# Transformer layers with dilated, cross, gated-linear, latent and neighbourhood attention

A Trainium2 kernel in raw Bass, and a series of changes to it. Each change is traced through the code, then its result is given.

The program is written once as five instruction lists, one `Queue` per engine; each call adds an operation together with the semaphore tokens it must wait for, and `emit` turns these into waits and increments. Weights stream from HBM through the `WF` slots in the order of `plan`, and projections run as three matmuls over high and low F32R parts (`product`) that accumulate in one PSUM bank. Score, projection and statistics results use the six `PS` banks, attention outputs the two `PO` banks, and a `Ring` slot is reused only after the tokens given to `release`. Attention puts queries on partitions and keys on columns, adds a bias tile where a unit has one, takes a softmax with its maximum, transposes the weights on the TensorEngine and multiplies by the values. Where the bias tile is read from HBM with overlapping rows, queries are stored in reversed order inside each tile of 128 and the outputs are turned back by the copy that leaves PSUM.

## The inputs

The reference program's inputs, by name, type and shape:

~~~text
x: float32 [1, 256, 1024]
mem: float32 [1, 256, 1024]
w_in: float32 [1, 1024, 3072]
g_mix: float32 [1, 1024]
g_out_dil: float32 [1, 512]
g_out_moba: float32 [1, 512]
w_out: float32 [1, 1024, 1024]
rel_bias: float32 [16, 32]
g_cross: float32 [1, 1024]
g_mem: float32 [1, 1024]
w_q_mem: float32 [1, 1024, 1024]
w_kv_mem: float32 [1, 1024, 2048]
w_o_mem: float32 [1, 1024, 1024]
g_ffn: float32 [1, 1024]
w_gate: float32 [1, 1024, 2816]
w_up: float32 [1, 1024, 2816]
conv_w: float32 [1, 3, 2816]
conv_b: float32 [1, 2816]
w_down: float32 [1, 2816, 1024]
g_final: float32 [1024]
c_2: float32 [1, 1024]
ctx_2: float32 [1, 256, 1024]
c_ctx_2: float32 [1024]
ada_w_2: float32 [2, 1024, 9216]
ada_b_2: float32 [2, 9216]
ffn1_w_in_2: float32 [2, 1024, 5632]
ffn1_w_out_2: float32 [2, 2816, 1024]
ffn2_w_in_2: float32 [2, 1024, 5632]
ffn2_w_out_2: float32 [2, 2816, 1024]
even_w_in_2: float32 [1, 1024, 2144]
gla_wg2_f_2: float32 [1, 16, 256]
gla_bg_f_2: float32 [1, 256]
gla_wg2_b_2: float32 [1, 16, 256]
gla_bg_b_2: float32 [1, 256]
gla_norm_g_2: float32 [1, 128]
mla_q_norm_g_2: float32 [1, 384]
mla_kv_norm_g_2: float32 [1, 128]
mla_w_uq_2: float32 [1, 384, 768]
mla_w_ukv_2: float32 [1, 128, 1024]
even_w_out_2: float32 [1, 1024, 1024]
na_w_in_2: float32 [1, 1024, 3072]
na_rpb_2: float32 [1, 16, 15, 31]
na_w_out_2: float32 [1, 1024, 1024]
~~~

## The kernel

This version passes the check below. Parts that the changes do not touch are left out, as marked.

~~~python
from contextlib import ExitStack
import numpy as np
import concourse.bass as bass
from concourse import mybir
F32 = mybir.dt.float32
F32R = mybir.dt.float32r
U32 = mybir.dt.uint32
ALU = mybir.AluOpType
ACT = mybir.ActivationFunctionType
AX = mybir.AxisListType
P = 128
D = 1024
KT = 8
S = 256
T2 = 512
DFF = 2816
HALF = 11
EPS = 1e-6
NEG = -1e30
ALPHA = 4.0 ** 0.25
SLOT = 2048
ADA_W = 9216
GLA_LEVELS = [2, 4, 8, 16, 32, 64, 128]
def rel_bucket(n):
    n = np.maximum(n, 0)
    nf = np.maximum(n, 1).astype(np.float32)
    large = 16 + (np.log(nf / np.float32(16)) / np.float32(np.log(128.0)) * np.float32(16)).astype(np.int32)
    return np.where(n < 16, n, np.minimum(large, 31))
CONSTS = {}
def const_layout():
    at, out = 0, {}
    for name, n in (("ident", 128), ("ones", 128), ("gmask", 1024), ("namask", 64), ("rope_c", 256), ("rope_s", 256),
                    ("eps", 1), ("one", 1)):
        out[name] = (at, n)
        at += n
    return out, at
def const_array():
    lay, n = const_layout()
    c = np.zeros((P, n), np.float32)
    def put(name, a):
        o, w = lay[name]
        c[:a.shape[0], o:o + w] = a
    put("ident", np.eye(P, dtype=np.float32))
    put("ones", np.ones((P, P), np.float32))
    i = np.arange(P)
    masks = [np.eye(P, dtype=bool)]
    for b in GLA_LEVELS:
        masks.append((i[:, None] // b == i[None, :] // b) & (i[:, None] // (b // 2) != i[None, :] // (b // 2)))
    put("gmask", np.concatenate(masks, 1).astype(np.float32))
    col = np.arange(64)
    start = np.clip(col - 8, 0, 48)
    win = (col[None, :] >= start[:, None]) & (col[None, :] < start[:, None] + 16)
    put("namask", np.tile(np.where(win, 0.0, NEG).astype(np.float32)[::-1], (2, 1)))
    t = np.arange(S)
    inv = (10000.0 ** (-np.arange(16, dtype=np.float32) / np.float32(16))).astype(np.float32)
    ang = np.concatenate([(t // 64).astype(np.float32)[:, None] * inv, (t % 64).astype(np.float32)[:, None] * inv], 1)
    cos, sin = np.cos(ang).T.astype(np.float32), np.sin(ang).T.astype(np.float32)
    put("rope_c", np.tile(np.concatenate([cos, cos]), (2, 1)))
    put("rope_s", np.tile(np.concatenate([-sin, sin]), (2, 1)))
    put("eps", np.full((P, 1), EPS, np.float32))
    put("one", np.ones((P, 1), np.float32))
    return c
def bucket_array():
    k = np.arange(512)
    d = 255 - k
    z = np.zeros((32, 1024), np.float32)
    b = rel_bucket(d)
    z[b, k] = 1.0
    count = ((d >= 0) & (d <= 128)).astype(int) + ((d >= 0) & (d % 4 == 0)) + ((d >= 0) & (d % 16 == 0))
    z[0:8, 512:] = np.where(count > 0, np.log(np.maximum(count, 1)), NEG)
    z[8:16, 512:] = np.where(d >= 0, 0.0, NEG)
    return z
VECS = [("g_mix", 8), ("g_out", 8), ("g_cross", 8), ("g_mem", 8), ("g_ffn", 8), ("g_final", 8), ("cw0", 22), ("cw1", 22),
        ("cw2", 22), ("cb", 22), ("ada_b0", 72), ("ada_b1", 72), ("c", 8), ("c_ctx", 8), ("bg_f", 2), ("bg_b", 2),
        ("gla_g", 1), ("q_g", 3), ("kv_g", 1), ("relb", 16), ("wg_f", 256), ("wg_b", 256)]
def vec_layout():
    at, out = 0, {}
    for name, n in VECS:
        out[name] = (at, n)
        at += n
    return out, at
def rng(a, n):
    return np.arange(a, a + n)
def eo(a):
    return np.concatenate([a + np.arange(0, 64, 2), a + np.arange(1, 64, 2)])
def oe(a):
    return np.concatenate([a + np.arange(1, 64, 2), a + np.arange(0, 64, 2)])
def plan():
    out = []
    k8 = list(range(8))
    def wide(name, mat, n, base=0):
        for c in range(0, n, 256):
            out.append((name, k8, [(mat, rng(base + c, 256))]))
    def ffn(name, gate, up, off, down):
        for h in range(2):
            for j in range(HALF * h, HALF * h + HALF):
                out.append((name + "_gu", k8, [(gate, rng(P * j, P)), (up, rng(off + P * j, P))]))
            for n in range(KT):
                out.append((name + "_dn", list(range(HALF * h, HALF * h + HALF)), [(down, rng(P * n, P))]))
# ... lines 100 to 107 left out
    for l in range(2):
        wide(f"ada{l}", f"ada{l}", ADA_W)
        ffn(f"f1{l}", f"f1i{l}", f"f1i{l}", DFF, f"f1o{l}")
        if l == 0:
# ... lines 112 to 123 left out
            for c in range(4):
                out.append(("eout", [4, 5, 6, 7, 0, 1, 2, 3], [("eout", rng(256 * c, 256))]))
        else:
            wide("n_q", "na", 1024, 0)
            wide("n_k", "na", 1024, 1024)
# ... lines 129 to 132 left out
def chunk_floats(c):
    return len(c[1]) * sum(len(x) for _, x in c[2])
class Queue:
    def __init__(self, sem):
        self.sem, self.n, self.ops, self.seen = sem, 0, [], {}
    def waits(self, w):
        need = {}
        for x in flat(w):
            if x[1] > max(self.seen.get(x[0], (0, None))[0], need.get(x[0], (0, None))[0]):
                need[x[0]] = (x[1], x[2])
        self.seen.update(need)
        return [(v[1], v[0]) for v in need.values()]
    def __call__(self, fn, *w, inc=True):
        tok = None
        if inc:
            self.n += 1
            tok = (self.sem[0], self.n, self.sem[1])
        self.ops.append((self.waits(w), fn, (self.sem[1], 1) if inc else None))
        return tok
    def dma(self, fn, tok, *w):
        self.ops.append((self.waits(w), fn, (tok[2], 16)))
        return tok
    def wait(self, *w):
        self.ops.append((self.waits(w), None, None))
    def last(self):
        return (self.sem[0], self.n, self.sem[1])
    def emit(self, eng):
        for w, fn, inc in self.ops:
            for s, v in w:
                eng.wait_ge(s, v)
            if fn is not None:
                ins = fn(eng)
                if inc is not None:
                    ins.then_inc(*inc)
def flat(w):
    for x in w:
        if x is None:
            continue
        if isinstance(x, list):
            yield from flat(x)
        else:
            yield x
class Slot:
    def __init__(self, ap):
        self.ap, self.full, self.free, self.busy = ap, [], [], False
class Ring:
    def __init__(self, aps):
        self.slots, self.i = [Slot(a) for a in aps], 0
    def take(self):
        s = next(x for x in self.slots[self.i:] + self.slots[:self.i] if not x.busy)
        self.i = (self.slots.index(s) + 1) % len(self.slots)
        s.busy = True
        return s
def release(slot, *toks):
    slot.free, slot.busy = list(toks), False
def build(nc, a_x, a_mem, a_ctx, a_const, a_bucket, a_vec, a_rpb, a_w, a_out, stop=None):
    ctx = ExitStack()
    with ctx:
        program(nc, ctx, a_x, a_mem, a_ctx, a_const, a_bucket, a_vec, a_rpb, a_w, a_out, stop)
def program(nc, ctx, a_x, a_mem, a_ctx, a_const, a_bucket, a_vec, a_rpb, a_w, a_out, stop):
    PLAN = plan()
    starts = np.cumsum([0] + [P * chunk_floats(c) for c in PLAN])
    CL, CN = const_layout()
    VL, VN = vec_layout()
    def sb(name, n, dt=F32):
        return ctx.enter_context(nc.sbuf_tensor(name, [P, n], dt))
    sems = [0]
    def sem(name):
        sems[0] += 1
        return (name, ctx.enter_context(nc.semaphore(name)))
    X = sb("X", KT * T2)[:, :].rearrange("p (k t) -> p k t", k=KT)
    CST = sb("CST", CN)
    VEC = sb("VEC", VN)
    SC = sb("SC", KT * 32)[:, :].rearrange("p (k c) -> p k c", k=KT)
    MOD = sb("MOD", 2 * 72 * 2)[:, :].rearrange("p (l n r) -> p l n r", l=2, r=2)
    ROW = Ring([sb(f"ROW{i}", 256)[:, :] for i in range(2)])
    TMP = Ring([sb(f"TMP{i}", 512)[:, :] for i in range(8)])
    STAT = sb("STAT", 1024)
    SM = Ring([sb(f"SM{i}", 8)[:, :] for i in range(8)])
    WF = Ring([sb(f"WF{i}", SLOT)[:, :] for i in range(3)])
    WH = Ring([sb(f"WH{i}", SLOT, F32R)[:, :] for i in range(2)])
    WL = Ring([sb(f"WL{i}", SLOT, F32R)[:, :] for i in range(2)])
    with nc.sbuf_tensor("Hh", [P, KT * T2], F32R) as Hh_, nc.sbuf_tensor("Hl", [P, KT * T2], F32R) as Hl_:
        pass
    HAh, HAl = sb("HAh", KT * T2), sb("HAl", KT * T2)
    with nc.sbuf_tensor("HIDh", [P, HALF * T2], F32R) as HIDh_, nc.sbuf_tensor("HIDl", [P, HALF * T2], F32R) as HIDl_:
        pass
    AR = sb("AR", 16896)
# ... lines 221 to 224 left out
    banks = [ctx.enter_context(nc.psum_tensor(f"ps{i}", [P, 512], F32)) for i in range(8)]
    PS = Ring([b[:, :] for b in banks[:6]])
    PO = Ring([b[:, :] for b in banks[6:]])
# ... lines 228 to 230 left out
    def one_dma(name):
        s = sem("s_" + name)
        return (s[0], 16, s[1])
    def cst(name, rows=P):
        o, n = CL[name]
        return CST[0:rows, o:o + n]
    def vec(name, j=0, n=1, rows=P):
        o, _ = VL[name]
        return VEC[0:rows, o + j:o + j + n]
    def view(ap, off, *dims):
        return bass.AP(ap.tensor, ap.offset + off, [list(ap.ap[0])] + [list(d) for d in dims])
    def turned(ap):
        return view(ap, P - 1, [P, 2], [-1, P])
    def by_tile(ap):
        return view(ap, 0, [P, 2], [1, P])
    def tt(q, out, a, b, op, *w):
        return q(lambda e: e.tensor_tensor(out, a, b, op), *w)
    def ts(q, out, a, s1, s2, op0, op1, *w):
        return q(lambda e: e.tensor_scalar(out, a, s1, s2, op0, op1) if op1 is not None
                 else e.tensor_scalar(out, a, s1, None, op0), *w)
    def stt(out, a, s, b, op0, op1, *w):
        return dve(lambda e: e.scalar_tensor_tensor(out=out, in0=a, scalar=s, in1=b, op0=op0, op1=op1), *w)
    def cp(q, out, a, *w):
        return q(lambda e: e.copy(out, a) if q is act else e.tensor_copy(out, a), *w)
    def af(out, a, f, *w, bias=None, scale=1.0, acc=None):
        kw = {"scale": scale}
        if bias is not None:
            kw["bias"] = bias
        if acc is not None:
            kw["accum_out"] = acc
        return act(lambda e: e.activation(out, a, f, **kw), *w)
    def mm(out, lhsT, rhs, start, stop, *w, inc=False, loose=False):
        return pe(lambda e: e.matmul(out, lhsT, rhs, start=start, stop=stop, skip_group_check=loose), *w, inc=inc)
    def parts(hi, lo, src, *w, eng=None):
        a = cp(eng or act, hi, src, *w)
        return [a, tt(dve, lo, src, hi.bitcast(F32), ALU.subtract, a, *w)]
# ... lines 267 to 297 left out
    def next_chunk(name):
        i = stream["used"]
        assert PLAN[i][0] == name, (PLAN[i][0], name)
        stream["used"] += 1
        while stream["split"] <= i:
            split_next()
        if stream["split"] == i + 1:
            split_next()
        h, l = stream["parts"][i]
        n, k = chunk_floats(PLAN[i]), len(PLAN[i][1])
        return (h.ap[:, 0:n].rearrange("p (k c) -> p k c", k=k), l.ap[:, 0:n].rearrange("p (k c) -> p k c", k=k),
                [h.full, l.full], (h, l))
    def done(chunk, tok):
        release(chunk[3][0], tok)
        release(chunk[3][1], tok)
    def product(out, lh, ll, rh, rl, first, last, w, inc):
        mm(out, lh, rh, first, False, *w)
        mm(out, lh, rl, False, False)
        return mm(out, ll, rh, False, last, inc=inc)
# ... lines 317 to 351 left out
    def rstd(srcs, n, T, which, sq_free=None):
        b = PS.take()
        for i, (ap, w) in enumerate(srcs):
            t = TMP.take()
            a = af(t.ap[:, 0:T], ap, ACT.Square, w, t.free)
            m = mm(b.ap[:, 0:T], ones, t.ap[:, 0:T], i == 0, i == len(srcs) - 1, a, t_const, b.free, inc=True)
            release(t, m)
        r = STAT[:, 512 * which:512 * which + T]
        a = af(r, b.ap[:, 0:T], ACT.Ln, m, stat["free"][which], t_const, scale=1.0 / n, bias=cst("eps"))
        release(b, a)
        return r, af(r, r, ACT.Exp, a, scale=-0.5)
    def rms_parts(srcs, gains, dst, T, which, dst_free):
        r, tr = rstd(srcs, P * len(srcs), T, which)
        out, d = [], None
        for i, (ap, w) in enumerate(srcs):
            t = TMP.take()
            d = stt(t.ap[:, 0:T], ap, gains[i], r, ALU.mult, ALU.mult, tr, w, t.free, t_vec)
            toks = parts(dst[i][0], dst[i][1], t.ap[:, 0:T], d, dst_free)
            release(t, *toks)
            out.append(toks)
        stat["free"][which] = [d]
        return out
    ident = cst("ident")
    def attention(units, scale):
        n = len(units)
        state = {}
        def scores(u):
# ... lines 379 to 382 left out
            W = u["seg"][-1][1]
            p, sm = TMP.take(), SM.take()
            ready, src = [tok], b.ap
            if u["bias"] is not None:
                src = p.ap
                at = 0
                ready = []
# ... lines 390 to 394 left out
                release(b, *ready)
            sc = 1.0 if u["bias"] is not None else scale
            den = []
            ends = []
            top = []
            for g, (c0, c1) in enumerate(u["seg"]):
                m = sm.ap[:, g:g + 1]
                a = dve(lambda e, m=m, c0=c0, c1=c1: e.tensor_reduce(m, src[:, c0:c1], AX.X, ALU.max, negate=True),
                        ready, sm.free)
                if sc != 1.0:
                    a = ts(dve, m, m, sc, None, ALU.mult, None, a)
                top.append(a)
            for g, (c0, c1) in enumerate(u["seg"]):
                m, s = sm.ap[:, g:g + 1], sm.ap[:, 2 + g:3 + g]
                a = af(p.ap[:, c0:c1], src[:, c0:c1], ACT.Exp, top, ready, p.free, bias=m, scale=sc, acc=s)
                ends.append(a)
                den.append(a)
# ... lines 412 to 420 left out
        def turn(u):
            p, toks = state[u["id"]]
            W = u["seg"][-1][1]
            b, t = PS.take(), TMP.take()
            for c in range(0, W, P):
                tok = pe(lambda e, c=c: e.transpose(b.ap[:, c:c + P], p.ap[:, c:c + P], ident), toks, b.free, t_const)
            release(p, tok)
            a = cp(act, t.ap[:, 0:W], b.ap[:, 0:W], tok, t.free)
            release(b, a)
            state[u["id"]] = (t, a)
        def weigh(u):
            t, a = state.pop(u["id"])
            if u["new"]:
                state["o"] = PO.take()
            b = state["o"]
            for rows, cols, v, f, to, first, last, vt in u["pv"]:
                tok = mm(b.ap[rows, cols], v, t.ap[:, f:to], first, last, a, b.free, vt, inc=True, loose=True)
            release(t, tok)
            if u["end"] is not None:
                release(b, u["end"](b, tok))
# ... lines 441 to 452 left out
    sp.dma(lambda e: e.dma_start(X[:, :, 0:S], a_x.rearrange("p (k t) -> p k t", k=KT)), t_x)
    load_next()
    load_next()
    BK = AR[0:32, 0:1024]
    sp.dma(lambda e: e.dma_start(BK, a_bucket), t_bk)
    sp.dma(lambda e: e.dma_start(X[:, :, S:T2], a_mem.rearrange("p (k t) -> p k t", k=KT)), t_mem)
    grow = AR[0:16, 1024:1536]
    TB = AR[:, 10752:16896].rearrange("p (h n) -> p h n", h=16)
    scratch = nc.dram_tensor("bias_rows", [16, 512], F32).ap()
    b = PS.take()
    a = mm(b.ap[0:16, :], vec("relb", 0, 16, 32), BK[:, 0:512], True, True, t_vec, t_bk, inc=True)
    a = tt(dve, grow, b.ap[0:16, :], BK[0:16, 512:1024], ALU.add, a)
    release(b, a)
    t_bias_free = a
    t_rows = one_dma("rows")
    sp.dma(lambda e: e.dma_start(scratch, grow), t_rows, a)
    s_tb = sem("s_tb")
    for i, off in enumerate((128, 0, 128)):
        t_tb = (s_tb[0], 16 * (i + 1), s_tb[1])
        sp.dma(lambda e, i=i, off=off: e.dma_start(
            TB[:, :, 128 * i:128 * i + 128], bass.AP(scratch.tensor, off, [[1, P], [512, 16], [1, P]])), t_tb, t_rows)
    xs = [(X[:, k, 0:S], t_x) for k in range(KT)]
    ms = [(X[:, k, S:T2], t_mem) for k in range(KT)]
    hu = [(Hh[:, k, 0:S], Hl[:, k, 0:S]) for k in range(KT)]
    hm = [(Hh[:, k, S:T2], Hl[:, k, S:T2]) for k in range(KT)]
    tu = rms_parts(xs, [vec("g_mix", k) for k in range(KT)], hu, S, 0, None)
    tm = rms_parts(ms, [vec("g_mem", k) for k in range(KT)], hm, S, 1, None)
    au = [(*hu[k], tu[k]) for k in range(KT)]
    am = [(*hm[k], tm[k]) for k in range(KT)]
    QK = AR[:, 0:4096].rearrange("p (n t) -> p n t", t=S)
    VT = AR[:, 4096:6144].rearrange("p (s n) -> p s n", s=2)
    KM = AR[:, 6144:8192].rearrange("p (n t) -> p n t", t=S)
    VM = AR[:, 8192:10240].rearrange("p (s n) -> p s n", s=2)
    qk_tok, v_tok = [None] * 16, []
    def to_qk(base):
        def f(j, b, tok):
            src = turned(b.ap) if base % 8 == 0 else by_tile(b.ap)
            qk_tok[base + j] = cp(dve if j % 2 else act, by_tile(QK[:, base + j, :]), src, tok, t_bias_free, t_rows)
            return qk_tok[base + j]
        return f
    def to_v(dst, toks, base):
        def f(i, t, b, tok):
            toks.append(cp(act, dst[:, t, base + 256 * i:base + 256 * i + 256], b.ap[:, 0:256], tok))
            return toks[-1]
        return f
    lin("qa", 2, au, S, to_qk(0))
    lin("ka", 2, au, S, to_qk(4))
    lin_t("va", 2, au, 2, to_v(VT, v_tok, 0))
    lin("qb", 2, au, S, to_qk(8))
    lin("kb", 2, au, S, to_qk(12))
    u_read = lin_t("vb", 2, au, 2, to_v(VT, v_tok, 512))
    km_tok, vm_tok = [], []
    def to_km(j, b, tok):
        km_tok.append(cp(dve if j % 2 else act, KM[:, j, :], b.ap[:, 0:S], tok))
        return km_tok[-1]
    lin("km", 4, am, S, to_km)
    m_read = lin_t("vm", 4, am, 2, to_v(VM, vm_tok, 0))
    y_tok = []
    def to_y(k):
        def f(b, tok):
            y_tok.append(cp(act, by_tile(X[:, k, S:T2]), turned(b.ap), tok, m_norm))
            return y_tok[-1]
        return f
    m_norm = [t for k in tm for t in k] + [dve.last()]
    units = []
    for h in range(16):
        g = (h // 8) * 8
        r = slice(64 * (h % 2), 64 * (h % 2) + 64)
        q, k = QK[r, g + (h % 8) // 2, :], QK[r, g + 4 + (h % 8) // 2, :]
        w = [qk_tok[g + (h % 8) // 2], qk_tok[g + 4 + (h % 8) // 2]]
        v = [VT[:, s, 64 * h:64 * h + 64] for s in range(2)]
        units.append({
            "s": [(0, P, [(q[:, 0:P], k[:, 0:P])], w), (P, S, [(q[:, P:S], k)], w)],
            "seg": [(0, P), (P, 384)],
            "bias": [(0, 384, TB[:, h, :], [t_tb])],
            "pv": [(r, slice(0, S), v[0], 0, S, True, False, v_tok), (r, slice(P, S), v[1], S, 384, False, True, v_tok)],
            "new": h % 2 == 0, "end": to_y(h // 2) if h % 2 else None,
        })
    attention(units, 64 ** -0.5)
# ... lines 532 to 536 left out
    def add_to_x(j, b, tok):
        h_tok[j] = tt(dve, X[:, j, 0:S], X[:, j, 0:S], b.ap[:, 0:S], ALU.add, tok, h_tok[j], tu)
        return h_tok[j]
# ... lines 540 to 544 left out
    def to_qm(j, b, tok):
        qm_tok.append(cp(dve if j % 2 else act, QK[:, j, :], b.ap[:, 0:S], tok, qk_free))
        return qm_tok[-1]
    c_read = lin("qm", 4, ac, S, to_qm)
    o_tok = [None] * KT
    def to_o(h):
        def f(b, tok):
            out = []
            for j in range(2):
                k = 2 * h + j
                o_tok[k] = parts(hu[k][0], hu[k][1], b.ap[:, S * j:S * j + S], tok, c_read, out)
                out += o_tok[k]
            return out
        return f
    units = []
    for h in range(4):
        w = [qm_tok[2 * h:2 * h + 2], km_tok[2 * h:2 * h + 2]]
        units.append({
            "s": [(S * t, S, [(QK[:, 2 * h + j, P * t:P * t + P], KM[:, 2 * h + j, :]) for j in range(2)], w)
                  for t in range(2)],
            "seg": [(0, S), (S, T2)], "bias": None,
# ... lines 566 to 579 left out
            def take(j, b, tok):
                if j % 2 == 0:
                    st["g"] = gate(HALF * h + j // 2, b, tok)
                    return st["g"][2]
                t, a, _ = st["g"]
                d = tt(dve, t.ap[:, 0:T], t.ap[:, 0:T], b.ap[:, 0:T], ALU.mult, a, tok)
                n = j // 2
                toks = parts(HIDh[:, n, 0:T], HIDl[:, n, 0:T], t.ap[:, 0:T], d, hid_free["t"])
                release(t, *toks)
                hid.append((HIDh[:, n, :], HIDl[:, n, :], toks))
                return d
# ... lines 591 to 595 left out
    def conv_gate(n, b, tok):
        s, t = pad.take(), TMP.take()
        a = cp(act, s.ap[:, 2:258], b.ap[:, 0:S], tok, s.free, hid_free["t"])
        o = t.ap[:, 0:S]
        d = ts(dve, o, s.ap[:, 0:S], vec("cw0", n), vec("cb", n), ALU.mult, ALU.add, a, pz, t.free, t_vec)
        d = stt(o, s.ap[:, 1:257], vec("cw1", n), o, ALU.mult, ALU.add, d)
        d = stt(o, s.ap[:, 2:258], vec("cw2", n), o, ALU.mult, ALU.add, d)
        release(s, d)
        return t, af(o, o, ACT.Silu, d), a
# ... lines 605 to 613 left out
    def finish(n=None):
        t_out = one_dma("out")
        sp.dma(lambda e: e.dma_start(a_out.rearrange("p (k t) -> p k t", k=KT), X[:, :, 0:S]), t_out, x_tok)
        sp.wait(t_out)
        for q in (pe, dve, act, pool):
            sp.wait(q.last())
# ... lines 620 to 673 left out
    def gated_add(l, g, toks):
        def f(j, b, tok, T):
            out = []
            for r in range(T // S):
                c = slice(S * r, S * r + S)
                out.append(stt(X[:, j, c], b.ap[:, c], MOD[:, l, 8 * g + j, r:r + 1], X[:, j, c], ALU.mult, ALU.add,
                               tok, x_tok[j], toks))
            x_tok[j] = out
            return out
        return f
# ... lines 684 to 697 left out
    def silu_gate(T):
        def f(n, b, tok):
            t = TMP.take()
            a = af(t.ap[:, 0:T], b.ap[:, 0:T], ACT.Silu, tok, t.free)
            return t, a, a
        return f
    def swiglu_step(l, name, g, T, free, toks):
        hs = modulate(l, g, T, free, toks)
        add = gated_add(l, g + 2, toks)
        ffn(name, hs, T, silu_gate(T), lambda h, j, b, tok: add(j, b, tok, T))
        layer_norm(T)
        return [pe.last()]
    def ending():
        finish()
        emit()
# ... lines 713 to 715 left out
        def _(e):
            sp.emit(e)
        @block.tensor
        def _(e):
            pe.emit(e)
        @block.vector
        def _(e):
            dve.emit(e)
        @block.scalar
        def _(e):
            act.emit(e)
        @block.gpsimd
        def _(e):
            pool.emit(e)
# ... lines 730 to 734 left out
    if stop == "f10":
        return ending()
    ar_free = [pe.last(), dve.last(), act.last()]
    hs = modulate(0, 3, T2, h_free, mod0)
    GQ = AR[:, 0:1024].rearrange("p (n t) -> p n t", n=2)
    GK = AR[:, 1024:2048].rearrange("p (n t) -> p n t", n=2)
    GV = AR[:, 2048:4096].rearrange("p (s n) -> p s n", s=4)
    GR = AR[:, 4096:6144].rearrange("p (n t) -> p n t", n=4)
    PF = AR[:, 6144:8200].rearrange("p (d n s t) -> p d n s t", d=2, n=2, s=2)
    LV = Ring([AR[:, 8208 + 1024 * i:8208 + 1024 * i + 1024] for i in range(2)])
    QR = AR[:, 10256:11280].rearrange("p (n t) -> p n t", n=2)
    KR = AR[:, 11280:11792]
    QN = AR[:, 11792:13840].rearrange("p (n t) -> p n t", n=4)
    CR = AR[:, 13840:15888].rearrange("p (n t) -> p n t", n=4)
    AM = AR[:, 10256:16400]
    A_OWN = AM[:, 0:4096].rearrange("p (s h j i) -> p s h j i", s=2, h=4, j=2)
    A_CTX = AM[:, 4096:6144].rearrange("p (h j i) -> p h j i", h=4, j=2)
    gq_tok, gk_tok, gv_tok, gr_tok, c_tok = [], [], [], [], []
    def keep(toks, dst, scale=None):
        def f(j, b, tok):
            if scale is not None:
                toks.append(act(lambda e: e.mul(dst[:, j, :], b.ap, scale), tok, ar_free))
            else:
                toks.append(cp(dve if j % 2 else act, dst[:, j, :], b.ap, tok, ar_free))
            return toks[-1]
        return f
    lin("e_q", 1, hs, T2, keep(gq_tok, GQ, 0.125))
    lin("e_k", 1, hs, T2, keep(gk_tok, GK))
    def to_gv(i, t, b, tok):
        gv_tok.append(cp(act, GV[:, t, 256 * i:256 * i + 256], b.ap[:, 0:256], tok, ar_free))
        return gv_tok[-1]
    lin_t("e_v", 2, hs, 4, to_gv)
    def to_gr(j, b, tok):
        gr_tok.append(af(GR[:, j, :], b.ap, ACT.Silu, tok, ar_free))
        return gr_tok[-1]
    lin("e_r", 2, hs, T2, to_gr)
    lr = {}
    def to_lr(j, b, tok):
        lr["s"] = TMP.take()
        lr["t"] = cp(act, lr["s"].ap[0:32, :], b.ap[0:32, :], tok, lr["s"].free)
        return lr["t"]
    lin("e_lr", 1, hs, T2, to_lr)
    pf_tok = {}
    for d_, (wg, bg) in enumerate((("wg_f", "bg_f"), ("wg_b", "bg_b"))):
        for n in range(2):
            b = PS.take()
            m = mm(b.ap, vec(wg, P * n, P, 32), lr["s"].ap[0:32, :], True, True, lr["t"], t_vec, b.free, inc=True)
            e1, e2 = TMP.take(), TMP.take()
            a0 = a = af(e1.ap, b.ap, ACT.Abs, m, e1.free, t_vec, bias=vec(bg, n))
            a = af(e1.ap, e1.ap, ACT.Exp, a, scale=-1.0)
            a = af(e1.ap, e1.ap, ACT.Ln, a, t_const, bias=cst("one"))
            d = ts(dve, e2.ap, b.ap, vec(bg, n), 0.0, ALU.add, ALU.min, m, a0, e2.free)
            release(b, d)
            d = tt(dve, e2.ap, e2.ap, e1.ap, ALU.subtract, d, a)
            d0 = d
            out = []
            for s in range(2):
                row = PF[:, d_, n, s, :]
                z = dve(lambda e, row=row: e.memset(row[:, 0:1], 0.0), ar_free)
                out.append(dve(lambda e, row=row, s=s, e2=e2: e.tensor_tensor_scan(
                    row[:, 1:257], view(cst("ones"), 0, [0, S]), e2.ap[:, S * s:S * s + S], 0.0, ALU.mult, ALU.add), d0, z,
                    t_const))
                out.append(z)
            release(e1, d)
            release(e2, *out)
            pf_tok[d_, n] = out
            last_lr = m
    release(lr["s"], last_lr)
    lin("e_c", 2, hs, T2, keep(c_tok, CR))
    def rotate(dst, bx, tx, by, ty, *w):
        t1, t2 = TMP.take(), TMP.take()
        a = tt(dve, t1.ap[:, 0:S], bx.ap[:, 0:S], cst("rope_c"), ALU.mult, tx, t_const, t1.free)
        c = tt(dve, t2.ap[:, 0:S], by.ap[:, 0:S], cst("rope_s"), ALU.mult, ty, t_const, t2.free)
        d = tt(dve, dst[:, 0:S], t1.ap[:, 0:S], t2.ap[:, 0:S], ALU.add, a, c, *w)
        x = cp(act, dst[:, S:T2], bx.ap[:, S:T2], tx, a, *w)
        release(t1, d)
        release(t2, d)
        return [d, x], c
    def lin_pairs(name, acts, T, npair, finish_pair):
        c = next_chunk(name)
        nk = c[0].shape[1]
        for j in range(npair):
            held = []
            for n in (j, j + npair):
                b = PS.take()
                for k in range(nk):
                    hi, lo, full = acts[k]
                    tok = product(b.ap[:, 0:T], c[0][:, k, n * P:n * P + P], c[1][:, k, n * P:n * P + P], hi[:, 0:T],
                                  lo[:, 0:T], k == 0, k == nk - 1, [b.free, c[2], full], k == nk - 1)
                held.append((b, tok))
            if j == npair - 1:
                done(c, tok)
            finish_pair(j, *held)
        return tok
    kr_tok = []
    def kr_pair(j, x, y):
        toks, c = rotate(KR, x[0], x[1], y[0], y[1], ar_free)
        release(x[0], *toks)
        release(y[0], c)
        kr_tok.extend(toks)
    e_read = lin_pairs("e_kr", hs, T2, 1, kr_pair)
    hq = [(Hh[:, k, :], Hl[:, k, :]) for k in range(KT)]
    tq = rms_parts([(CR[:, k, :], c_tok[k]) for k in range(3)], [vec("q_g", k) for k in range(3)], hq[0:3], T2, 0, [e_read])
    tkv = rms_parts([(CR[:, 3, :], c_tok[3])], [vec("kv_g")], hq[3:4], T2, 1, [e_read])
    aq = [(*hq[k], tq[k]) for k in range(3)]
    akv = [(*hq[3], tkv[0])]
    qn_tok, qr_tok, kn_tok, mv_tok = [], [], [], []
    lin("uqn", 1, aq, T2, keep(qn_tok, QN))
    def qr_pair(j, x, y):
        toks, c = rotate(QR[:, j, :], x[0], x[1], y[0], y[1], ar_free)
        release(x[0], *toks)
        release(y[0], c)
        qr_tok.append(toks)
    lin_pairs("uqr", aq, T2, 2, qr_pair)
    KN = HAh[:, 2048:4096].rearrange("p (n t) -> p n t", n=4)
    MV = HAl[:, 2048:4096].rearrange("p (s n) -> p s n", s=4)
    def to_kn(j, b, tok):
        kn_tok.append(cp(dve if j % 2 else act, KN[:, j, :], b.ap, tok, e_read))
        return kn_tok[-1]
    def to_mv(i, t, b, tok):
        mv_tok.append(cp(act, MV[:, t, :], b.ap, tok, e_read))
        return mv_tok[-1]
    lin("ukn", 1, akv, T2, to_kn)
    uq_read = lin_t("ukv", 1, akv, 4, to_mv)
    ml_tok = [[] for _ in range(4)]
    def to_ml(h, r):
        def f(b, tok):
            c = slice(S * r, S * r + S)
            p = parts(Hh[:, h, c], Hl[:, h, c], b.ap[:, 0:S], tok, uq_read)
            ml_tok[h] += p
            return p
        return f
    units = []
    for h in range(4):
        g = slice(64 * (h % 2), 64 * (h % 2) + 64)
        w = [qn_tok[h], kn_tok[h], qr_tok[h // 2], kr_tok]
        for r in range(2):
            k0, nk = (0, T2) if r == 0 else (S, S)
            for t in range(2):
                c = slice(S * r + P * t, S * r + P * t + P)
                units.append({
                    "s": [(0, nk, [(QN[:, h, c], KN[:, h, k0:k0 + nk]), (QR[g, h // 2, c], KR[g, k0:k0 + nk])], w)],
                    "seg": [(0, nk)], "bias": None,
                    "pv": [(slice(0, P), slice(P * t, P * t + P), MV[:, k0 // P + s, P * h:P * h + P], P * s, P * s + P,
                            s == 0, s == nk // P - 1, mv_tok) for s in range(nk // P)],
                    "new": t == 0, "end": to_ml(h, r) if t == 1 else None,
                })
    attention(units, 192 ** -0.5)
# ... lines 883 to 885 left out
    for n in range(2):
        pf, pb = PF[:, 0, n, :, :], PF[:, 1, n, :, :]
        w = [pf_tok[0, n], pf_tok[1, n]]
        for li, B in enumerate([1] + GLA_LEVELS + [256, 512]):
# ... lines 890 to 892 left out
            if B == 1:
                ready = []
                q, k = GQ[:, n, :], GK[:, n, :]
                qt, kt = [gq_tok[n]], [gk_tok[n]]
            else:
                if B <= S:
                    def v(ap, off, step=None):
                        return view(ap, off, [257, 2], [B, nb], [1 if step is None else 0, hb])
                    def o(ap, off):
                        return view(ap, off, [S, 2], [B, nb], [1, hb])
# ... lines 903 to 908 left out
                    qsrc, ksrc = GQ[:, n, :], GK[:, n, :]
                else:
                    fl, fc = PF[:, 0, n, 0, :], PF[:, 0, n, 1, :]
                    bl, bc = PF[:, 1, n, 0, :], PF[:, 1, n, 1, :]
                    e4 = [
                        cp(dve, dq[:, 0:S], fl[:, 1:257], w, kq.free),
                        tt(dve, dq[:, S:T2], view(bl, 256, [0, S]), bl[:, 0:S], ALU.subtract, w, kq.free),
                        tt(dve, dk[:, 0:S], view(fc, 256, [0, S]), fc[:, 1:257], ALU.subtract, w, kq.free),
                        cp(dve, dk[:, S:T2], bc[:, 0:S], w, kq.free),
                    ]
                    qsrc = view(GQ[:, n, 0:S], 0, [0, 2], [1, S])
                    ksrc = view(GK[:, n, S:T2], 0, [0, 2], [1, S])
                a = af(kq.ap, kq.ap, ACT.Exp, e4, scale=1.0 / 16.0)
                if B <= S:
                    qt = [tt(pool, dq, dq, qsrc, ALU.mult, a, gq_tok[n])]
                    kt = [tt(dve, dk, dk, ksrc, ALU.mult, a, gk_tok[n])]
                else:
                    two = lambda ap: view(ap, 0, [S, 2], [1, S])
                    qt = [tt(pool, two(dq), two(dq), qsrc, ALU.mult, a, gq_tok[n])]
# ... lines 928 to 930 left out
            for e in range(2):
# ... lines 932 to 934 left out
                if B <= P:
# ... lines 936 to 938 left out
                    dst = view(A_OWN[:, 0, h, 0, :], 0, [2048, 2], [384, 2], [1, P])
                    src = view(b.ap, 0, [S, 2], [P, 2], [1, P])
                    mask = view(cst("gmask"), P * li, [0, 2], [0, 2], [1, P]).bitcast(U32)
                    if B == 1:
                        d = tt(dve, dst, src, view(cst("gmask"), 0, [0, 2], [0, 2], [1, P]), ALU.mult, tok, t_const, am_free)
                    else:
                        d = dve(lambda en, dst=dst, src=src, mask=mask: en.copy_predicated(dst, mask, src), tok,
                                own_tok[0, h], t_const)
                    release(b, d)
                    for s in range(2):
                        own_tok[s, h] = [d]
                elif B == S:
# ... lines 951 to 955 left out
                    dst = view(A_OWN[:, 0, h, 0, :], P, [2048, 2], [128, 2], [1, P])
                    d = cp(act, dst, view(b.ap, 0, [S, 2], [P, 2], [1, P]), tok, am_free)
                    release(b, d)
                    for s in range(2):
                        own_tok[s, h] = own_tok[s, h] + [d]
                else:
                    for j in range(2):
                        for r in range(2):
                            kc = slice(S * r + P * j, S * r + P * j + P)
                            tok = mm(b.ap[:, S * j:S * j + S], k[g, kc], q[g, S * r:S * r + S], r == 0, r == 1, qt, kt, b.free,
                                     inc=True)
                    d = cp(act, A_CTX[:, h, :, :], b.ap.rearrange("p (j i) -> p j i", j=2), tok, am_free)
                    release(b, d)
                    ctx_tok[h] = [d]
# ... lines 970 to 972 left out
    for h in range(4):
# ... lines 974 to 976 left out
        for j in range(2):
            mm(b.ap[:, 0:S], vs[j], A_OWN[:, 0, h, j, :], j == 0, False, w, loose=True)
        for j in range(2):
            mm(b.ap[:, 0:S], vs[2 + j], A_CTX[:, h, j, :], False, j == 1, loose=True)
        for j in range(2):
            tok = mm(b.ap[:, S:T2], vs[2 + j], A_OWN[:, 1, h, j, :], j == 0, j == 1, inc=j == 1, loose=True)
# ... lines 983 to 1004 left out
    if stop == "f11":
        return ending()
    ar_free = [pe.last(), dve.last(), act.last()]
    TN = AR[:, 10240:16384].rearrange("p (h n) -> p h n", h=16)
    s_na = sem("s_na")
    tn4 = TN.rearrange("p h (r c) -> p h r c", r=6)
    def load_na(i, half, slot):
        src = bass.AP(a_rpb.tensor, a_rpb.offset + 128 * (half + slot), [[1, 64], [896, 16], [1, 64]])
        tok = (s_na[0], 16 * (i + 1), s_na[1])
        return sp.dma(lambda e: e.dma_start(tn4[64 * half:64 * half + 64, :, slot, :], src), tok, ar_free)
    for i in range(12):
        t_na = load_na(i, i % 2, i // 2)
    tn = TN.rearrange("p h (r c) -> p (h r) c", r=6)
    na_tok = tt(pool, tn, tn, view(cst("namask"), 0, [0, 96], [1, 64]), ALU.add, t_na, t_const)
    hs = modulate(1, 3, T2, h_free, mod1)
    NQ = AR[:, 0:2048].rearrange("p (n t) -> p n t", n=8)
    NK = AR[:, 2048:6144].rearrange("p (n t) -> p n t", n=8)
    NV = AR[:, 6144:10240].rearrange("p (s n) -> p s n", s=4)
    nq_tok, nk_tok, nv_tok = [], [], []
    def to_nq(j, b, tok):
        nq_tok.append(cp(dve if j % 2 else act, by_tile(NQ[:, j, :]), turned(b.ap), tok, ar_free))
        return nq_tok[-1]
    lin("n_q", 4, hs, S, to_nq)
    lin("n_k", 4, hs, T2, keep(nk_tok, NK))
    def to_nv(i, t, b, tok):
        nv_tok.append(cp(act, NV[:, t, 256 * i:256 * i + 256], b.ap[:, 0:256], tok, ar_free))
        return nv_tok[-1]
    n_read = lin_t("n_v", 4, hs, 4, to_nv)
    no_tok = [None] * KT
    def to_no(k):
        def f(b, tok):
            no_tok[k] = parts(by_tile(Hh[:, k, 0:S]), by_tile(Hl[:, k, 0:S]), turned(b.ap), tok, n_read)
            return no_tok[k]
        return f
    units = []
    for h in range(16):
        g = slice(64 * (h % 2), 64 * (h % 2) + 64)
        w = [nq_tok[h // 2], nk_tok[h // 2]]
        for t in range(2):
            f = 128 if t == 0 else 0
            units.append({
                "s": [(0, T2, [(NQ[g, h // 2, P * t:P * t + P], NK[g, h // 2, :])], w)],
                "seg": [(0, T2)],
                "bias": [(0, S, TN[:, h, f:f + S], [na_tok])],
                "pv": [(g, slice(P * t, P * t + P), NV[:, s, 64 * h:64 * h + 64], P * s, P * s + P, s == 0, s == 3, nv_tok)
                       for s in range(4)],
                "new": t == 0 and h % 2 == 0, "end": to_no(h // 2) if t == 1 and h % 2 else None,
            })
    attention(units, 64 ** -0.5)
# ... lines 1054 to 1062 left out
def lay(a):
    a = np.asarray(a).reshape(-1, KT, P)
    return np.ascontiguousarray(a.transpose(2, 1, 0)).reshape(P, -1)
def arrange(inp):
    i = {k: np.asarray(v) for k, v in inp.items()}
    mats = {"w_in": i["w_in"][0], "w_kv": i["w_kv_mem"][0], "w_out": i["w_out"][0], "w_q": i["w_q_mem"][0],
            "w_o": i["w_o_mem"][0], "w_gate": i["w_gate"][0], "w_up": i["w_up"][0], "w_down": i["w_down"][0],
            "even": i["even_w_in_2"][0], "uq": i["mla_w_uq_2"][0], "ukv": i["mla_w_ukv_2"][0], "eout": i["even_w_out_2"][0],
            "na": i["na_w_in_2"][0], "nout": i["na_w_out_2"][0]}
    for l in range(2):
        mats[f"ada{l}"] = i["ada_w_2"][l]
        mats[f"f1i{l}"], mats[f"f1o{l}"] = i["ffn1_w_in_2"][l], i["ffn1_w_out_2"][l]
        mats[f"f2i{l}"], mats[f"f2o{l}"] = i["ffn2_w_in_2"][l], i["ffn2_w_out_2"][l]
    out = []
    for name, rows, cols in plan():
        c = np.concatenate([mats[m][:, ix].reshape(-1, P, len(ix))[rows] for m, ix in cols], axis=2)
        out.append(np.ascontiguousarray(c.transpose(1, 0, 2)).ravel())
    w = np.concatenate(out)
    VL, VN = vec_layout()
    vec = np.zeros((P, VN), np.float32)
    def put(name, a, j=0):
        a = np.asarray(a).reshape(-1, P).T
        o = VL[name][0] + j
        vec[:, o:o + a.shape[1]] = a
    put("g_mix", i["g_mix"][0])
    put("g_out", i["g_out_dil"][0])
    put("g_out", i["g_out_moba"][0], 4)
    for n in ("g_cross", "g_mem", "g_ffn"):
        put(n, i[n][0])
    put("g_final", i["g_final"])
    for t in range(3):
        put(f"cw{t}", i["conv_w"][0, t])
    put("cb", i["conv_b"][0])
    for l in range(2):
        put(f"ada_b{l}", i["ada_b_2"][l])
    put("c", i["c_2"][0])
    put("c_ctx", i["c_ctx_2"])
    put("bg_f", i["gla_bg_f_2"][0])
    put("bg_b", i["gla_bg_b_2"][0])
    put("gla_g", i["gla_norm_g_2"][0])
    put("q_g", i["mla_q_norm_g_2"][0])
    put("kv_g", i["mla_kv_norm_g_2"][0])
    for name, a, r in (("relb", i["rel_bias"].T, 0), ("wg_f", i["gla_wg2_f_2"][0], 0), ("wg_b", i["gla_wg2_b_2"][0], 16)):
        o, n = VL[name]
        vec[r:r + a.shape[0], o:o + n] = a
    rpb = np.zeros((16, 7, 128), np.float32)
    rpb[:, :, 48:79] = i["na_rpb_2"][0][:, 4:11, :]
    return {"in_x": lay(i["x"]), "in_mem": lay(i["mem"]), "in_ctx": lay(i["ctx_2"]), "in_const": const_array(),
            "in_bucket": bucket_array(), "in_vec": vec, "in_rpb": rpb, "in_w": w}
def declare(nc, arrays, stop=None):
    args = [nc.dram_tensor(n, list(a.shape), F32, kind="ExternalInput").ap() for n, a in arrays.items()]
    args.append(nc.dram_tensor("out_0", [P, KT * S], F32, kind="ExternalOutput").ap())
    build(nc, *args, stop)
def kernel(**inputs):
    import concourse.bacc as bacc
    from concourse.bass_utils import run_bass_kernel_spmd as run
    nc = bacc.Bacc("TRN2", target_bir_lowering=False, num_devices=1)
    arrays = arrange(inputs)
    declare(nc, arrays)
    r = run(nc, [arrays], core_ids=[0])
    o = r.results[0]["out_0"].reshape(P, KT, S)
    return np.ascontiguousarray(o.transpose(2, 1, 0)).reshape(1, S, D)
~~~

## The check

Each version is built for the chip and then run in the instruction-level simulator with its race detector on. The run must end, and the outputs must be finite and agree with the reference within bounds. A version can fail by a data race (a PSUM bank conflict among them), a semaphore race, a deadlock, NaN or inf, wrong values, a read of memory that it has not written, or a refusal by the build. The simulator fills memory that was never written with NaN and refuses most reads of bytes that still belong to an earlier tile.

## Change 1, to the kernel above

This one passes the check and is taken as given; a later change starts from it.

~~~diff
--- before.py
+++ after.py
@@ -810,6 +810,17 @@
         release(t1, d)
         release(t2, d)
         return [d, x], c
+    kr = {}
+    def to_kr(j, b, tok):
+        if j == 0:
+            kr["x"] = (b, tok)
+            return None
+        bx, tx = kr["x"]
+        kr["t"], c = rotate(KR, bx, tx, b, tok, ar_free)
+        release(bx, *kr["t"])
+        return c
+    class _Held:
+        pass
     def lin_pairs(name, acts, T, npair, finish_pair):
         c = next_chunk(name)
         nk = c[0].shape[1]
@@ -1109,16 +1120,17 @@
     rpb[:, :, 48:79] = i["na_rpb_2"][0][:, 4:11, :]
     return {"in_x": lay(i["x"]), "in_mem": lay(i["mem"]), "in_ctx": lay(i["ctx_2"]), "in_const": const_array(),
             "in_bucket": bucket_array(), "in_vec": vec, "in_rpb": rpb, "in_w": w}
-def declare(nc, arrays, stop=None):
+def make(arrays, stop=None):
+    import concourse.bacc as bacc
+    nc = bacc.Bacc("TRN2", target_bir_lowering=False, num_devices=1)
     args = [nc.dram_tensor(n, list(a.shape), F32, kind="ExternalInput").ap() for n, a in arrays.items()]
     args.append(nc.dram_tensor("out_0", [P, KT * S], F32, kind="ExternalOutput").ap())
     build(nc, *args, stop)
+    return nc
 def kernel(**inputs):
-    import concourse.bacc as bacc
     from concourse.bass_utils import run_bass_kernel_spmd as run
-    nc = bacc.Bacc("TRN2", target_bir_lowering=False, num_devices=1)
     arrays = arrange(inputs)
-    declare(nc, arrays)
+    nc = make(arrays)
     r = run(nc, [arrays], core_ids=[0])
     o = r.results[0]["out_0"].reshape(P, KT, S)
     return np.ascontiguousarray(o.transpose(2, 1, 0)).reshape(1, S, D)
~~~

## Change 2, on top of change 1

~~~diff
--- before.py
+++ after.py
@@ -50,7 +50,7 @@
     col = np.arange(64)
     start = np.clip(col - 8, 0, 48)
     win = (col[None, :] >= start[:, None]) & (col[None, :] < start[:, None] + 16)
-    put("namask", np.tile(np.where(win, 0.0, NEG).astype(np.float32)[::-1], (2, 1)))
+    put("namask", np.tile(np.where(win, 0.0, NEG).astype(np.float32), (2, 1)))
     t = np.arange(S)
     inv = (10000.0 ** (-np.arange(16, dtype=np.float32) / np.float32(16))).astype(np.float32)
     ang = np.concatenate([(t // 64).astype(np.float32)[:, None] * inv, (t % 64).astype(np.float32)[:, None] * inv], 1)
~~~

The change drops the row reversal `[::-1]` from the `namask` constant, so each 64-row half lists the window rows in ascending column order. Two things are to be checked: whether row p of `namask` describes the query that `to_nq` places on partition p of the score tile, and whether the mask added to `TN` follows the same row order as the bias rows that `load_na` fetches.

`to_nq` fills `by_tile(NQ[:, j, :])` from `turned(b.ap)`, and `turned` is `view(ap, P - 1, [P, 2], [-1, P])`. Column 128t + p of `NQ`, which is partition p of score tile t, therefore holds token 128t + 127 - p. With 64 tokens to a grid row, partition 64·half + r carries query column 63 - r. Row r of the new constant is `win[r]`. Partition 0 of tile 0 is token 127, query column 63, whose window is key columns 48 to 63; row 0 permits 0 to 15.

`load_na` reads `[[1, 64], [896, 16], [1, 64]]`, so row r and key column c get table entry r + c. `arrange` stores the 31 offsets at `48:79`, centre 63, which makes row r the bias of query column 63 - r. The Pool add that yields `na_tok` thus joins a descending bias to an ascending mask. The two windows are disjoint for r up to 23 and from 40 on: 48 of 64 rows put `NEG` on every own key their query should see. The 256 context columns carry no bias, so the softmax stays finite but its weights are wrong.

Verdict: it gives wrong values.

Result: the version gave wrong values.

~~~text
output 0 (1, 256, 1024): relative error 1.883e-01 (under 2e-2 is asked for); farthest at (0, 138, 832): 0.5831669569015503 for -0.8285492062568665
~~~

## Change 3, to the kernel above

~~~diff
--- before.py
+++ after.py
@@ -50,7 +50,7 @@
     col = np.arange(64)
     start = np.clip(col - 8, 0, 48)
     win = (col[None, :] >= start[:, None]) & (col[None, :] < start[:, None] + 16)
-    put("namask", np.tile(np.where(win, 0.0, NEG).astype(np.float32)[::-1], (2, 1)))
+    put("namask", np.tile(np.where(win, 0.0, NEG).astype(np.float32), (2, 1)))
     t = np.arange(S)
     inv = (10000.0 ** (-np.arange(16, dtype=np.float32) / np.float32(16))).astype(np.float32)
     ang = np.concatenate([(t // 64).astype(np.float32)[:, None] * inv, (t % 64).astype(np.float32)[:, None] * inv], 1)
~~~

The change builds `namask` from the window table in its natural row order instead of the reversed order, still tiled twice over the 128 partitions. Two things are to be checked: whether the order of the bias rows in `TN` agrees with the row order of `namask`, and whether each `namask` row holds the window of the query that `turned` in `to_nq` puts on that partition.

The source pattern in `load_na` is `[[1, 64], [896, 16], [1, 64]]`: one element per partition and one per key column. Row r of a 64-row half receives entry r + c for key column c. The table is filled at `rpb[:, :, 48:79]`, so zero offset sits at 63 and r + c = 63 + c - q gives query column q = 63 - r. Bias rows in `TN` descend in query column. The new `namask` rows ascend, row r being `win[r]`, and `view(cst("namask"), 0, [0, 96], [1, 64])` adds them partition by partition.

`turned` starts at offset `P - 1` and steps by -1, so `to_nq` puts token 128t + 127 - p on partition p, again query column 63 - r. Take r = 10: the query is column 53, whose window starts at 45 and covers 45 to 60. Row 10 of the mask starts at 2 and covers 2 to 17. In each grid row of keys, all 16 proper keys get -1e30, while 16 foreign ones stay open with bias entries 12 to 27, which are zero. `to_no` then stores these wrongly weighted values for the query's own token.

Verdict: it gives wrong values.

Result: the version gave wrong values.

~~~text
output 0 (1, 256, 1024): relative error 1.883e-01 (under 2e-2 is asked for); farthest at (0, 138, 832): 0.5831669569015503 for -0.8284474015235901
~~~

## Change 4, to the kernel above

~~~diff
--- before.py
+++ after.py
@@ -486,8 +486,7 @@
     qk_tok, v_tok = [None] * 16, []
     def to_qk(base):
         def f(j, b, tok):
-            src = turned(b.ap) if base % 8 == 0 else by_tile(b.ap)
-            qk_tok[base + j] = cp(dve if j % 2 else act, by_tile(QK[:, base + j, :]), src, tok, t_bias_free, t_rows)
+            qk_tok[base + j] = cp(dve if j % 2 else act, QK[:, base + j, :], b.ap[:, 0:S], tok, t_bias_free, t_rows)
             return qk_tok[base + j]
         return f
     def to_v(dst, toks, base):
~~~

The change makes `to_qk` copy the first 256 PSUM columns straight into `QK` for queries and keys alike, without `turned` or `by_tile`. Two things are to be checked: whether the query order in `QK` matches the row order of the bias in `TB`, and whether the `turned` copy in `to_y` writes each attention output to its own token column of `X`.

`TB` is loaded with `[[1, P], [512, 16], [1, P]]` at offsets 128, 0, 128, so partition p and column c take entry off + p + c of a bias row. `bucket_array` sets distance d = 255 - k. At offset 128 this is d = 127 - p - c, the distance from query 127 - p to key c. At offset 0 it is 255 - p - c, from query 255 - p. The bias rows descend in query order. The straight copy puts query 128t + p on partition p: query 0 meets d = 127 - c and may see all 128 keys of its tile, while query 127 meets d = -c and may see key 0 only. Keys are unaffected, since `by_tile` covers columns 0 to 255 in plain order.

The `pv` products leave the output of partition i in PSUM column 128t + i. `to_y` still reads `turned(b.ap)` and stores that column at token 128t + 127 - i. Token n thus receives a result with its own bias and mask, but scored with the query vector of its mirror token in the tile. No position is its own mirror, so every token except token 0, which sees key 0 alone and gives it weight 1 whatever the query, is weighted with another token's query in all 16 heads.

Verdict: it gives wrong values.

Result: the version gave wrong values.

~~~text
output 0 (1, 256, 1024): relative error 1.359e+00 (under 2e-2 is asked for); farthest at (0, 10, 446): -4.330135345458984 for 5.492399215698242
~~~
